# A change to a kernel

A Trainium2 kernel in raw Bass. Each change is traced through the code before it is run; then its result is given, and at the end why.

## The inputs

From the reference program:

~~~python
D_MODEL = 1024
BATCH = 1
SEQ = 256
DEPTH = 1
POOL_WIDTH = D_MODEL // 2
POOL_WINDOWS = (2, 4, 8, 16)
POOL_GROUPS = len(POOL_WINDOWS)
POOL_GROUP_DIM = POOL_WIDTH // POOL_GROUPS
HEAD_DIM = 64
ATTN_WIDTH = D_MODEL - POOL_WIDTH
ATTN_HEADS = ATTN_WIDTH // HEAD_DIM
MIX_WIDTH = POOL_WIDTH + ATTN_WIDTH
MOBA_BLOCK = 256
MOBA_TOPK = 3
Q_CHUNK = 128
ROPE_THETA = 10000.0
MEM_LEN = 256
XATTN_HEADS = 4
XATTN_HEAD_DIM = D_MODEL // XATTN_HEADS
D_FF = 2816
CONV_WIDTH = 3
EPS = 1e-6
GRID_W = 64
CTX_LEN = 256
N_HEADS = 6
QK_NOPE_DIM = 128
QK_ROPE_DIM = 64
V_HEAD_DIM = 128
Q_LORA_RANK = 384
KV_LORA_RANK = 256
MLA_WIDTH = N_HEADS * V_HEAD_DIM
FOURIER_GROUPS = 4
FOURIER_GROUP_DIM = 64
FOURIER_WIDTH = FOURIER_GROUPS * FOURIER_GROUP_DIM
MIX_WIDTH_2 = MLA_WIDTH + FOURIER_WIDTH
IN_PROJ_WIDTH = FOURIER_WIDTH + Q_LORA_RANK + KV_LORA_RANK + QK_ROPE_DIM
ROPE_BASE = 10000.0
Q_BLOCK = 128
N_EXPERTS = 32
TOP_K = 4
D_FF_2 = 1024
SWIGLU_LIMIT = 7.0
RMS_EPS = 1e-6
def setup_inputs(seed=0):
    out = dict(first_inputs(seed))
    for name, value in second_inputs(seed + 1).items():
        if name != "x":
            out[name + "_2"] = value
    return out
def setup_inputs(seed=0):
    import zlib
    import numpy as np
    out = dict(_drawn_inputs(seed))
    spreads = {}
    factors = {'q_norm_g': 2.785,
     'norm_xattn_g': 3.32,
     'xq_norm_g': 3.2,
     'conv_b': 4.195,
     'b_mod_2': 2.775,
     'norm_attn_pre_2': 3.139,
     'norm_attn_post_2': 3.244,
     'norm_ffn_post_2': 5.172,
     'norm_q_lat_2': 7.01,
     'norm_kv_lat_2': 5.187,
     'b_router_2': 3.148,
     'b_gate_2': 8.0,
     'b_up_2': 8.0,
     'b_down_2': 8.0}
    for name, (base, spread) in spreads.items():
        noise = np.random.default_rng([zlib.crc32(name.encode()), seed]).standard_normal(out[name].shape)
        drawn = base * np.exp(spread * noise) if base else spread * noise
        out[name] = __import__('jax').numpy.asarray(drawn.astype(out[name].dtype))
    for name, factor in factors.items():
        out[name] = (out[name] * factor).astype(out[name].dtype)
    return out
~~~

## The kernel

This version passes the check below. Parts that the changes do not touch are left out, as marked.

~~~python
import concourse.bass as bass
import numpy as np
from concourse import mybir
from contextlib import ExitStack
D, T, P = 1024, 256, 128
DC = D // P
RING = 12
TILES = 16
HEADS, HEAD = 8, 64
XHEADS, XHEAD = 4, 256
FF = 2816
FF_CHUNKS = FF // P
LHEADS, NOPE, ROPE, VDIM = 6, 128, 64, 128
QLAT, KVLAT, FOUR = 384, 256, 256
EXPERTS, TOPK = 32, 4
# ... lines 16 to 135 left out
GAIN_N = PARAM["mix_g"][1]
assert PARAM["mix_g"][0] == 0
def build_program(nc, input_in, mem_in, ctx_in, front_w, gate_w, up_w, down_w, table_in,
# ... lines 139 to 141 left out
    ACT, ALU, AX = mybir.ActivationFunctionType, mybir.AluOpType, mybir.AxisListType
    MUL, ADD, SUB = ALU.mult, ALU.add, ALU.subtract
    stack = ExitStack()
    with stack:
# ... lines 146 to 152 left out
        X = first[:, GAIN_N:GAIN_N + DC * T].rearrange("p (c t) -> p c t", c=DC)
# ... lines 154 to 169 left out
        stats = sb("stats", [P, 96])
# ... lines 171 to 174 left out
        ones = sb("ones", [P, P])
# ... lines 176 to 215 left out
        XTOK = X[:, :, :].rearrange("p (t a) n -> p t (a n)", t=2)
# ... lines 217 to 222 left out
        expert_act = [flat(MIX2, 4), flat(MIX2, 6)]
        gate_n, up_n = flat(SQ, 0), flat(SQ, 2)
        gate_f, up_f = gate_n, up_n
        down_n = flat(SQ, 4)
        b_down = par[:, PARAM_N - T:PARAM_N]
        table_e = flat(MIX2, 6).rearrange("p (i e) -> p i e", i=16)
        GT, GT_last = SQ[:, 7, :], CT[:, 0, :]
        gates_t = choice[:, :, :, :].rearrange("p t k e -> p (t k e)")
        logits_e = SQ[:, 0, :]
        PICKG = SQ[:, 6, :].rearrange("p (t s) -> p t s", t=2)
        spent = iter(range(SPENT_N))
        def reused(n):
            at = next(spent)
            for _ in range(n - 1):
                next(spent)
            return tab[:, at:at + n]
        router_w_at, router_g_at = reused(T), reused(T)
        router_w = router_w_at.rearrange("p (c e) -> p c e", c=DC)
        router_g = router_g_at.rearrange("p (c e) -> p c e", c=DC)
        b_gate = router_w_at.rearrange("p (e c) -> p e c", c=DC)
        b_up = router_g_at.rearrange("p (e c) -> p e c", c=DC)
        logits = reused(64).rearrange("p (t e) -> p t e", t=2)
        router_b = reused(32)
        spare = router_b
        ff_second_read = tab[:, 2 * T + 96:2 * T + 96 + 512]
        PICK = reused(T).rearrange("p (t s) -> p t s", t=2)
        picked = reused(64).rearrange("p (t e) -> p t e", t=2)
        rank = reused(64).rearrange("p (t e) -> p t e", t=2)
        counts, blocks_e, blocks_sum = reused(32), reused(32), reused(32)
        extra_f, extra_base = reused(16), reused(16)
        top_v = reused(16).rearrange("p (t k) -> p t k", t=2)
        top_f = reused(16).rearrange("p (t k) -> p t k", t=2)
        gates = ctx_rstd[:, 164:228].rearrange("p (t e) -> p t e", t=2)
        top_x = ctx_rstd[:, 228:244].rearrange("p (t k) -> p t k", t=2)
        extra_rank = ctx_rstd[:, 244:246]
        shift_e, shift_wide, shift_row = ctx_rstd[:, 160:161], ctx_rstd[:, 0:128], ctx_rstd[:, 128:160]
        stash = [flat(s, i, DC) for s, i in ((HOLD, 0), (M, 0), (VX, 0), (KX, 0), (BIG, 0), (PT, 0),
                                             (BIG, DC), (BIG, 2 * DC))]
        late_slab = stash[3:7]
        single_slab = [flat(H, 0, DC), flat(MIX, 0, DC), flat(CT, 0, DC)]
        mod_w = [flat(s, 0, DC) for s in (M, KX, PT)]
        first_mod_w = [flat(s, 0, DC) for s in (VX, KX, VX, KX, VX, H)] + [flat(BIG, DC, DC), flat(H, 0, DC)]
        def mod_home(n):
            if n < DC:
                return first_mod_w[n], 1 - n % 2, n // 2 + 1
            i = (n - DC) % 3
            return mod_w[i], i, (n - DC) // 3 + 1 + (DC // 2 if i < 2 else 0)
        mod_sum = [[flat(HOLD, 0, DC), flat(CT, 0, DC)], [flat(MIX2, 0, DC)], [flat(BIG, 2 * DC, DC)]]
        wide_gate_n, wide_gate_f = flat(M, 0, 4), flat(M, 4, 4)
        wide_up_n, wide_up_f = flat(VX, 0, 4), flat(VX, 4, 4)
        wide_sig, wide_act = wide_gate_n, wide_gate_f
        wide_down_n = wide_up_n
        bank = [stack.enter_context(nc.psum_tensor(f"bank{i}", [P, 512], F32)) for i in range(8)]
        total = bank[0:4]
        bank_gate, bank_up, bank_down, bank_turn = bank[4:8]
        logits_of = [bank_gate[:, t * P:(t + 1) * P] for t in range(2)]
        shift_at = bank_gate[:, 2 * P:2 * P + 2]
        turned_of = [bank_up[:, t * EXPERTS:(t + 1) * EXPERTS] for t in range(2)]
        rank_of_half = [bank_up[:, (2 + t) * EXPERTS:(3 + t) * EXPERTS] for t in range(2)]
        counts_at = bank_gate[:, 288:288 + EXPERTS]
        shift_row_at = bank_up[:, 5 * EXPERTS:6 * EXPERTS]
        ff_total = bank[4:8]
        score_bank = [bank[4:6], bank[6:8]]
        cross_bank = bank[4:8]
        chunk_here = [sem(f"chunk_here{i}") for i in range(RING)]
        expert_here = [sem(f"expert_here{i}") for i in range(RING)]
        refill_here = [sem(f"first_refill_here{i}") for i in range(2)]
        product_done = sem("product_done")
        evacuated = [sem(f"evacuated{i}") for i in range(4)]
        stash_here = [sem(f"stash_here{i}") for i in range(STASH)]
        single_here = [sem(f"single_here{i}") for i in range(len(SINGLES))]
        late_here = [sem(f"late_here{i}") for i in range(len(LATE))]
        s_in = {n: sem(f"loaded_{n}") for n in
                ("x0", "x1", "par", "mem", "ctx", "tab", "pool", "dft", "moe_tables", "moe_bias", "wr",
                 "mix_gain", "out_gain")}
        s_sq = sem("squares_ready")
        s_wide_sq = sem("wide_squares_ready")
        s_sum = sem("squares_added")
        s_add = sem("squares_step")
        s_mod = sem("modulation_step")
        mod_here = [sem(f"modulation_here{i}") for i in range(3)]
        s_quarter = sem("quarter_sums_ready")
        s_merge = sem("quarters_merged")
        s_row_of = sem("condition_rows_ready")
        s_q_root = sem("cross_query_roots")
        s_ff_gained = sem("first_up_input_ready")
        s_x_gained = sem("first_input_ready")
        first_here = [sem(f"first_quarter_chunk_here{i}") for i in range(2)]
        s_f_sum = sem("ff_input_summed")
        s_f_root = sem("ff_input_root")
        s_ff_first = sem("first_up_scaled")
        s_h = sem("normed_ready")
        s_wide_h = sem("wide_normed_ready")
        s_rs = sem("times_rstd_ready")
        s_mod_h = sem("modulated_ready")
        s_res = sem("residual_ready")
        s_act = sem("act_step")
        s_dve = sem("dve_step")
        s_root = sem("root_ready")
        s_soft = sem("probs_ready")
        s_exp = sem("exp_ready")
        s_max = sem("scores_ready")
        s_scored = sem("latent_scores_done")
        s_cross_scored = sem("cross_scores_done")
        s_rot = sem("rotated_ready")
        s_pooled = sem("pooled_ready")
        s_halves = sem("halves_exchanged")
        s_silu_c = sem("silu_c_ready")
        s_ff_up = sem("ff_up_done")
        s_ff_base = sem("ff_conv_base")
        s_ff_conv = sem("ff_conv_done")
        s_ff_silu = sem("ff_silu_done")
        s_ff_tap = sem("ff_tap_done")
        s_xrank = sem("extra_rank_ready")
        s_ff_act = sem("ff_act_ready")
        s_ff_down = sem("ff_down_done")
        s_ff_sums = sem("ff_sums_done")
        s_ff_seven = sem("ff_seven_product_done")
# ... lines 341 to 385 left out
        s_lt = sem("logits_turned")
# ... lines 387 to 408 left out
        def normed_chunk(eng, stage, c):
            eng.wait_ge(s_wide_h, WIDE_NORMED.index(stage) * DC + c + 1)
# ... lines 411 to 691 left out
        def _(pe):
# ... lines 693 to 717 left out
            def keep_warm(n, idle=None):
                for _ in range(n):
                    pe.matmul((idle or bank[7])[:, 0:P], ones[:, :], ones[:, :], start=True, stop=True)
            def sum_squares(name, of, ready):
                o = begin(name)
                for k in range(DC):
                    ready(k)
                    mm = pe.matmul(o[:, 0:T], ones[:, :], of[:, k, :], start=(k == 0), stop=(k == DC - 1))
# ... lines 726 to 728 left out
            def sum_added(o, of, chunks, stage):
                summed(pe, stage)
                for k in range(chunks):
                    mm = pe.matmul(o[:, 0:T], ones[:, :], of[:, k, :], start=(k == 0), stop=(k == chunks - 1))
# ... lines 733 to 785 left out
            for w in "qk":
                for j in range(2):
                    project(f"{w}{j}", (FIRST_CHUNK[w] + j) * TILES, DC, h_of,
                            ready=(lambda k: normed_chunk(pe, "x", k)) if (w, j) == ("q", 0) else None)
# ... lines 790 to 810 left out
            def head_sums(name, j, stage):
                o = begin(name)
                summed(pe, stage)
                end(pe.matmul(o[:, :], ones[:, :], SQ[:, 4 * j:4 * j + 4:2, :], start=True, stop=True))
# ... lines 815 to 877 left out
            def query_sums(j):
                summed(pe, f"xq{j}")
                o = begin(f"xqs{j}")
                for i in range(2):
                    for t in range(2):
                        mm = pe.matmul(o[:, 2 * i + t:2 * i + t + 1], SQ[:, 4 * j + 2 * i, t * P:(t + 1) * P],
                                       ones[:, 0:1], start=True, stop=True)
                end(mm)
            for j in range(4):
                if j:
                    quartered(f"xq{j}")
                else:
                    project("xq0", FIRST_CHUNK["xq"] * TILES, DC, h_of, ready=lambda k: normed_chunk(pe, "xn", k))
                    summed(pe, "xn")
                    o = begin("xn_sum")
                    for t in range(2):
                        for c in range(2):
                            mm = pe.matmul(o[:, t:t + 1], SQ[:, c, t * P:(t + 1) * P], ones[:, 0:1],
# ... lines 896 to 899 left out
            def cross_scores(h):
                normed_stage(pe, "kx1")
                read(pe, f"xq{h}")
                for t in range(2):
                    for c in range(2):
                        mm = pe.matmul(cross_bank[h][:, t * T:(t + 1) * T],
# ... lines 906 to 1000 left out
            for half in range(2):
# ... lines 1002 to 1007 left out
                if half == 0:
                    summed(pe, "f")
                    for c in range(2):
                        mm = pe.matmul(bank[4][:, 0:T], ones[:, :], SQ[:, c, :], start=(c == 0), stop=(c == 1))
# ... lines 1012 to 1016 left out
            ff_up_matmuls(1, ff_up(1, slot, here, True), lambda k: normed_chunk(pe, "f", k))
# ... lines 1018 to 1051 left out
            end(pe.matmul(o[:, :], ones[:, :], SQ[:, 0:2, :], start=True, stop=True))
# ... lines 1053 to 1056 left out
            for c in range(3):
                mm = pe.matmul(o[:, 0:T], ones[:, :], SQ[:, 4 + c, :], start=(c == 0), stop=(c == 2))
# ... lines 1059 to 1129 left out
            def residual_rows(j):
                t, half = divmod(j, 2)
                o = begin(f"xt{j}")
                for c in range(4):
                    mm = pe.transpose(o[:, c * P:(c + 1) * P], X[:, 4 * half + c, t * P:(t + 1) * P], ident)
# ... lines 1135 to 1183 left out
                for c in range(DC):
                    if c % 4 == 0:
                        read(pe, f"yt{2 * t + c // 4}")
                    q = c % 4
                    mm = pe.matmul(logits_of[t][32 * q:32 * (q + 1), :], router_g[:, c, :],
                                   YT[t][:, c * P:(c + 1) * P], start=(c < 4), stop=(c >= 4))
                mm.then_inc(s_lg, 1)
            def turn_logits(t):
                pe.wait_ge(s_lge, t + 1)
                pe.matmul(turned_of[t], logits_e[:, t * P:(t + 1) * P], const("fold"),
                          start=True, stop=True).then_inc(s_lt, 1)
            for k in range(4):
                read(pe, f"ao{k}")
            end(mix_product(begin("w2o0"), mix_of(0, 0), mix_tile(0, 0)))
            pe.wait_ge(s_in["wr"], 32)
            for c in range(DC):
                q = c % 4
                mm = pe.matmul(shift_at[32 * q:32 * (q + 1), :], router_w[:, c, :], mod[:, 3 * DC + c, :],
                               start=(c < 4), stop=(c >= 4))
            mm.then_inc(s_shift, 1)
            for k in range(4, LHEADS):
                read(pe, f"ao{k}")
            end(mix_product(begin("w2o1"), mix_of(1, 0), mix_tile(1, 0)))
            mix_sums_here(1)
            end(mix_product(begin("w2o2"), mix_s[0], mix_sum(mix_t1)))
            mix_sums_here(2)
            end(mix_product(begin("w2o3"), mix_s[1], mix_tile(0, 0)))
            pe.wait_ge(s_shift_w, 1)
            pe.matmul(shift_row_at, shift_wide, const("fold"), start=True, stop=True).then_inc(s_shift, 1)
            end(mix_product(begin("w2o4"), mix_s[3], mix_tile(1, 1)))
            mix_sums_here(3)
            end(mix_product(begin("w2o5"), mix_s[2], mix_tile(0, 1)))
            turn_rows(0)
            mix_sums_here(4)
            o = begin("w2o6")
            last = mix_of(1, 1), mix_sum(mix_t4)
            mix_product(o, *last, range(0, 2))
            router_product(0)
            mix_product(o, *last, range(2, 3))
            turn_logits(0)
            end(mix_product(o, *last, range(3, 4)))
            def gather_half(t, half):
                to = (bank_down, bank_turn)[half]
                for c in range(4):
                    at = (4 * half + c) * P
                    mm = pe.matmul(to[:, c * P:(c + 1) * P], XTOK[:, t, at:at + P], PICK[:, t, :],
                                   start=(t == 0 and c == 0), stop=(t == 1), skip_group_check=True)
                return mm
            keep_warm(8, slot_bank("gt"))
            turn_rows(1)
            pe.wait_ge(s_choice, 1)
            pe.matmul(rank_of_half[0], const("before"), picked[:, 0, :], start=True,
                      stop=True).then_inc(s_rk, 1)
            keep_warm(2, slot_bank("gt"))
# ... lines 1238 to 1252 stand in the diff
                for t in range(2):
                    for q in range(4):
                        mm = pe.matmul(o[32 * q:32 * (q + 1), t * P:(t + 1) * P], gates[:, t, :], ident,
                                       start=True, stop=True)
                end(mm)
            def sum_base():
                for name in ("w2o6", "yt2", "yt3", "gt"):
                    read(pe, name)
                pe.wait_ge(s_in["moe_tables"], 16)
                for part in range(2):
                    if part:
                        pe.wait_ge(s_base, 4)
                    for t in range(2):
                        for half in range(2):
                            q = 2 * half + part
                            of = slice(32 * q, 32 * (q + 1))
                            mm = pe.matmul(total[2 * t + half][:, part * T:(part + 1) * T],
                                           gates_t[of, t * P:(t + 1) * P], b_down[of, :],
                                           start=(part == 0), stop=True, skip_group_check=True)
                            if part == 0:
                                mm.then_inc(s_base, 1)
            def gather(g, bank_read):
                pe.wait_ge(s_picked, g + 1)
                for half, to in enumerate((bank_down, bank_gate)):
                    if half == 1:
                        bank_read()
                    for c in range(4):
                        for t in range(2):
                            at = (4 * half + c) * P
                            mm = pe.matmul(to[:, c * P:(c + 1) * P], XTOK[:, t, at:at + P],
                                           PICK[:, t, :], start=(t == 0), stop=(t == 1))
                    mm.then_inc(s_gath, 1)
            def in_ring(r, moved=None):
                slot = (r + FIRST_SLOT) % RING
                here = 16 * (r // RING + 1)
                if moved is None and r in (RING, RING + 2):
                    pe.wait_ge(refill_here[(r - RING) // 2], 16)
                elif moved is None and r in SINGLY:
                    pe.wait_ge(expert_here[slot + 1], 16)
                else:
                    pe.wait_ge(expert_here[slot - slot % 2], here if moved is None else moved + here)
                return ring[:, slot, :]
            def expert_product(to, tokens, chunks, first, turns):
                for c in chunks:
                    at = first + c
                    if turns is None and at in SINGLES:
                        pe.wait_ge(single_here[SINGLES.index(at)], 16)
                        weights = single_slab[SINGLES.index(at)]
                    elif turns is None and at in STASHED:
                        pe.wait_ge(stash_here[at - STASHED.start], 16)
                        weights = stash[at - STASHED.start]
                    elif turns is None and at in LATE:
                        pe.wait_ge(late_here[at - LATE.start], 16)
                        weights = late_slab[at - LATE.start]
# ... lines 1307 to 1328 left out
            def turn_weights():
                for t in range(2):
                    mm = pe.transpose(bank_gate[:, t * P:(t + 1) * P], PICKG[:, t, :], ident)
# ... lines 1332 to 1343 left out
            def last_down(half, chunks):
                to = (bank_up, bank_down)[half]
# ... lines 1346 to 1367 left out
            def expert(e, m, turns, first, next_pair, here=None, combined=None, later=False, base=False, final=False):
                if m == 0:
                    pe.wait_ge(s_xs, here * 2)
                expert_product(bank_gate, member(m), range(4), first, turns)
# ... lines 1372 to 1376 left out
                expert_product(bank_up, member(m), range(2), first + PART, turns)
# ... lines 1378 to 1382 left out
                expert_product(bank_up, member(m), range(2, 4), first + PART, turns)
# ... lines 1384 to 1405 left out
            for half in range(2):
                gather_half(1, half).then_inc(s_gath, 1)
            pe.wait_ge(s_counts, 1)
            for c in range(PART):
                pe.wait_ge(s_xs, c + 1)
                expert_product(bank_gate, member(0), range(c, c + 1), 0, None)
            expert_product(bank_up, member(0), range(2), PART, None)
            pe.wait_ge(s_gate_n, 1)
            turn_blocks(gate_n, s_gate_t)
            expert_product(bank_up, member(0), range(2, 4), PART, None)
# ... lines 1416 to 1438 left out
            def double_expert(e):
# ... lines 1440 to 1442 left out
                wide_product((bank_gate, bank_up), wide_tokens, first, None)
# ... lines 1444 to 1446 left out
                turn_wide(wide_gate_n, (bank_gate, bank_up), s_gate_t)
# ... lines 1448 to 1453 left out
                turn_wide(wide_up_n, (bank_turn, bank_up), s_up_t)
                combine(e)
                gather(pair_at + 1, lambda: pe.wait_ge(s_up_b, e + 1))
            def expert_after_double(e):
                first, pair_at = chunk_of(e), (e + 1) // 2
                pe.wait_ge(s_xs, 4 * pair_at + 4)
                expert_product(bank_gate, member(0), range(4), first, None)
                expert_product(bank_up, member(0), range(2), first + PART, None)
                pe.wait_ge(s_gate_n, e + 1)
                turn_blocks(gate_n, s_gate_t)
                expert_product(bank_up, member(0), range(2, 4), first + PART, None)
# ... lines 1465 to 1520 left out
            with pe.If(n > 0):
                with pe.Fori(0, n) as i:
# ... lines 1523 to 1527 left out
                    expert_product(bank_gate, member(0), range(4), EXPERT_CHUNKS - BESIDE, i)
                    expert_product(bank_up, member(0), range(2), EXPERT_CHUNKS - BESIDE + PART, i)
# ... lines 1530 to 1533 left out
                    expert_product(bank_up, member(0), range(2, 4), EXPERT_CHUNKS - BESIDE + PART, i)
# ... lines 1535 to 1537 left out
                    keep_warm(11, bank_up)
                    pe.wait_ge(s_ea, item + 1)
                    expert_product(bank_down, activated(0), range(4), EXPERT_CHUNKS - BESIDE + 2 * PART, i)
                    keep_warm(3, bank_up)
# ... lines 1542 to 1544 left out
        def _(act):
            n_act, n_sq = [0], [0]
            def step(ins):
                ins.then_inc(s_act, 1)
                n_act[0] += 1
                act.wait_ge(s_act, n_act[0])
# ... lines 1551 to 1554 left out
            def wide_squares(pair_ready, of=lambda j: X[:, 2 * j:2 * j + 2, :], to=SQ):
# ... lines 1556 to 1558 left out
            def gained_squares(ready, to, gain, done):
                for j in range(4):
                    ready(j)
                    for c in (2 * j, 2 * j + 1):
                        act.activation(to[:, c, :], X[:, c, :], ACT.Copy, scale=param(gain, c)).then_inc(done, 1)
                    act.activation(SQ[:, 2 * j:2 * j + 2, :], X[:, 2 * j:2 * j + 2, :], ACT.Square)\
# ... lines 1565 to 1578 left out
            def load_table(function):
                act.activation(stats[:, 80:81], eps[:, 0:1], function)
# ... lines 1581 to 1625 left out
            def exps(ranges, unit, at, in_, scale):
                act.wait_ge(s_max, unit + 1)
                for i, (a, b) in enumerate(ranges):
                    ins = act.activation(PR[:, at, a:b], in_[:, a:b], ACT.Exp,
                                         bias=stats[:, 2 * (unit % 8) + i:2 * (unit % 8) + i + 1],
                                         scale=scale,
                                         accum_out=stats[:, 32 + 2 * (unit % 8) + i:
# ... lines 1633 to 1667 left out
            def cross_exps(h):
                unit = HEADS + h
                act.wait_ge(s_max, unit + 1)
                for t in range(2):
                    at = 2 * (unit % 8) + t
                    ins = act.activation(PR[:, h, t * T:(t + 1) * T], cross_bank[h][:, t * T:(t + 1) * T],
                                         ACT.Exp, bias=stats[:, at:at + 1],
                                         scale=q_scale[:, 2 * h + t:2 * h + t + 1],
                                         accum_out=stats[:, 32 + at:33 + at])
# ... lines 1677 to 1823 left out
            def row_squares(of, at, half):
                return act.activation(junk[half], of, ACT.Square,
                                      accum_out=stats[:, at + half:at + half + 1])
# ... lines 1827 to 1829 left out
            def mean_base(at, base):
                step(act.activation(stats[:, base:base + 1], stats[:, at:at + 1], ACT.Identity,
                                    bias=eps[:, 0:1], scale=1.0 / D))
            def mean_root(at, base, to, done):
                act.activation(stats[:, to:to + 1], stats[:, at:at + 1], ACT.Sqrt,
                               bias=stats[:, base:base + 1], scale=1.0 / D).then_inc(done, 1)
# ... lines 1836 to 1857 left out
            def tokens(g, second=bank_gate):
# ... lines 1859 to 1868 left out
            for t in range(2):
                act.activation(top_x[:, t, 0:4], top_v[:, t, 0:4], ACT.Exp, bias=stats[:, 64 + t:65 + t],
                               scale=1.0, accum_out=stats[:, 66 + t:67 + t]).then_inc(s_gate_v, 1)
                act.wait_ge(s_gate_v, t + 1)
            def gate_and_up(item, gate_done, up_done, b, first=False):
# ... lines 1874 to 1876 left out
                act.activation(gate_n, bank_gate[:, :], ACT.Copy).then_inc(s_gate_n, 1)
# ... lines 1878 to 1882 left out
                act.activation(up_n, bank_up[:, :], ACT.Copy).then_inc(s_up_n, 1)
# ... lines 1884 to 1891 left out
            def double_expert(e):
                act.wait_ge(s_chunk, e * ITEM_CHUNKS)
                act.activation(wide_gate_n[:, 0:HALF], bank_gate[:, :], ACT.Copy)
                act.activation(wide_gate_n[:, HALF:D], bank_up[:, :], ACT.Copy).then_inc(s_gate_n, 1)
# ... lines 1896 to 1918 left out
            act.activation(down_n, bank_up[:, :], ACT.Copy).then_inc(s_down_n, 1)
# ... lines 1920 to 1931 left out
            def out_squares(t, half):
                act.activation(up_n, total[2 * t + half][:, :], ACT.Square,
                               accum_out=stats[:, 70 + 2 * t + half:71 + 2 * t + half]).then_inc(s_out_sq, 1)
# ... lines 1935 to 1944 left out
        def _(dve):
            n_dve, n_h, n_soft, n_rot = [0], [0], [0], [0]
            def step(ins, to=s_dve, n=n_dve):
                ins.then_inc(to, 1)
                n[0] += 1
                dve.wait_ge(to, n[0])
# ... lines 1951 to 1957 left out
            def norm_residual(gain, rstd):
                for c in range(DC):
                    dve.scalar_tensor_tensor(out=H[:, c, :], in0=X[:, c, :], scalar=param(gain, c),
# ... lines 1961 to 2010 left out
            step(dve.memset(ones[:, :], 1.0))
            step(dve.memset(eps[:, :], EPS))
            for j in range(4):
                dve.wait_ge(s_in[f"x{j // 2}"], 16)
                for c in (2 * j, 2 * j + 1):
                    dve.tensor_scalar(KX[:, c, :], X[:, c, :], param("mix_g", c), None, MUL)\
# ... lines 2017 to 2094 left out
            def normalise(ranges, unit, at):
                s = stats[:, 32 + 2 * (unit % 8):34 + 2 * (unit % 8)]
# ... lines 2097 to 2103 left out
            def causal_max(h):
# ... lines 2105 to 2109 left out
                dve.tensor_reduce(stats[:, 2 * h:2 * h + 1], p[:, 0:P], AX.X, ALU.max, negate=True)
                step(dve.tensor_reduce(stats[:, 2 * h + 1:2 * h + 2], p[:, P:3 * P], AX.X, ALU.max,
                                       negate=True), s_max, n_max)
# ... lines 2113 to 2149 left out
            def quarters_added(name):
                j, work = int(name[2]), quarter_work[name[:2]]
                x = wide(X, 2 * j)
# ... lines 2153 to 2159 left out
                evac(dve, dve.tensor_tensor(x[:, 3 * P:4 * P], o[:, 3 * P:4 * P], x[:, 3 * P:4 * P], ADD), name + "a")
                dve.tensor_tensor(x[:, P:3 * P], both, x[:, P:3 * P], ADD)
                step(dve.tensor_tensor(x[:, 3 * P:4 * P], both[:, 0:P], x[:, 3 * P:4 * P], ADD), s_merge, n_merge)
                full(dve, name)
                evac(dve, dve.tensor_tensor(x[:, 0:3 * P], slot_bank(name)[:, 0:3 * P], x[:, 0:3 * P], ADD), name)
            def quarters_out(name, of):
                six, o = quarter_work[quarter_stage(name)][:, 0:P], slot_bank(name + "a")
                full(dve, name + "a")
                step(dve.tensor_copy(of[:, 0:P], o[:, 0:P]), s_merge, n_merge)
                step(dve.tensor_tensor(six, o[:, P:2 * P], of[:, 0:P], ADD), s_merge, n_merge)
                step(dve.tensor_tensor(two(of[:, P:3 * P]), two(o[:, 2 * P:4 * P]), over(six, 2), ADD), s_merge, n_merge)
                evac(dve, dve.tensor_tensor(of[:, 3 * P:4 * P], o[:, 3 * P:4 * P], of[:, P:2 * P], ADD), name + "a")
                full(dve, name)
                evac(dve, dve.tensor_tensor(of[:, 0:3 * P], slot_bank(name)[:, 0:3 * P], of[:, 0:3 * P], ADD), name)
            def added(name):
                j = int(name[2])
                full(dve, name)
                evac(dve, dve.tensor_tensor(X[:, 2 * j:2 * j + 2, :], pair(slot_bank(name)),
                                            X[:, 2 * j:2 * j + 2, :], ADD), name)
            quarter_weights("wo1")
            quarter_inputs("wo", lambda: [read(dve, f"o{j}") for j in range(4)])
            quarter_weights("wo2")
            added("wo0")
            quarter_weights("wo3")
            quarters_added("wo1")
            quarters_added("wo2")
            add_squares("xn", 1)
            add_squares("xn", 2)
            quarters_added("wo3")
            quarter_weights("xq1")
            add_squares("xn", 3)
            quarter_inputs("xq", lambda: normed_chunk(dve, "xn", DC - 1))
            full(dve, "xn_sum")
            evac(dve, dve.tensor_scalar(x_mean[:, :], slot_bank("xn_sum")[:, 0:2], EPS / D, EPS * EPS,
                                        MUL, ADD), "xn_sum")
            quarter_weights("xq2")
            quarters_out("xq1", wide(QK, 2))
            quarter_weights("xq3")
            def query_mean(j):
                name = f"xqs{j}"
                full(dve, name)
                evac(dve, dve.scalar_tensor_tensor(
                    out=pair(q_scale[:, 4 * j:4 * j + 4]), in0=pair(slot_bank(name)[:, 0:4]),
                    scalar=1.0 / XHEAD, in1=over(x_mean[:, :], 2), op0=MUL, op1=ADD), name)
            def query_scale(j):
                dve.wait_ge(s_q_root, j + 1)
                step(dve.reciprocal(q_scale[:, 4 * j:4 * j + 4], q_scale[:, 4 * j:4 * j + 4]))
            squared(dve, "xq1")
            add_heads(0)
            quarters_out("xq2", wide(QK, 4))
            query_mean(0)
            query_scale(0)
            quarters_out("xq3", wide(QK, 6))
            squared(dve, "xq3")
            add_heads(1)
# ... lines 2215 to 2224 stand in the diff
                normalise(((0, T), (T, 2 * T)), HEADS + h, h)
            cross_max(0)
            query_mean(1)
            query_scale(1)
            cross_max(1)
            cross_normalise(0)
            cross_max(2)
            cross_normalise(1)
            cross_max(3)
            cross_normalise(2)
            cross_normalise(3)
            quarter_weights("xo1")
            quarter_weights("xo2")
            def ff_weight_sums(f):
                i = SEVEN.index(f)
                w, slot, here = ff_ring(f)
                t1, t2, t4 = ff_b[i % 2]
                dve.wait_ge(chunk_here[slot], here)
                if i >= 2:
                    dve.wait_ge(s_ff_up, SEVEN[i - 2] + 1)
                b00, b10, b01, b11 = [weight_part(w, k_half, half) for half in range(2) for k_half in range(2)]
                dve.tensor_tensor(t1, b01, b00, SUB).then_inc(s_ff_sums, 1)
                dve.wait_ge(s_ff_sums, WEIGHT_SUMS[f] + 1)
                dve.tensor_tensor(b01, b11, b01, SUB).then_inc(s_ff_sums, 1)
                dve.tensor_tensor(t2, b11, t1, SUB).then_inc(s_ff_sums, 1)
                dve.wait_ge(s_ff_sums, WEIGHT_SUMS[f] + 3)
                dve.tensor_tensor(t4, b10, t2, SUB).then_inc(s_ff_sums, 1)
            quarter_inputs("xo", lambda: [read(dve, f"co{h}") for h in range(4)])
            take_mod(0)
            squared(dve, "ctx")
            halve(KX, "ctx")
            added("xo0")
            quarter_weights("xo3")
            quarters_added("xo1")
            ff_weight_sums(2)
            add_squares("f", 1)
            quarters_added("xo2")
            add_squares("f", 2)
            quarters_added("xo3")
            add_squares("f", 3)
            def norm_context(j):
                if j == 0:
                    read(dve, "ctx_sum")
                    dve.wait_ge(s_in["ctx"], 16)
                    step(dve.reciprocal(ctx_rstd[:, :], ctx_rstd[:, :]))
                    for c in range(DC):
                        ins = dve.scalar_tensor_tensor(out=CT[:, c, :], in0=CT[:, c, :],
                                                       scalar=gains[:, 1, c:c + 1], in1=ctx_rstd[:, :],
                                                       op0=MUL, op1=MUL)
                    step(ins)
                elif j == 1:
                    for c in range(DC):
                        ins = dve.tensor_scalar(CT[:, c, :], CT[:, c, :], mod[:, c, 1:2], None, ADD)
                    normed(ins)
            dve.wait_ge(s_f_root, 1)
            step(dve.reciprocal(SQ[:, 0, :], SQ[:, 0, :]))
            norm_residual("ffn_g", SQ[:, 0, :])
            dve.wait_ge(s_ff_up, 1)
            dve.tensor_tensor(first_up, pair(ff_bank[0][:, :]), over(SQ[:, 0, :], 2), MUL).then_inc(s_ff_first, 1)
            def ff_taps(f, b):
                dve.wait_ge(s_ff_base, f + 1)
                for half in range(2):
                    ps, to = ff_source(f, half), ff_conv[half][b]
                    for back, taps in ((1, "conv_w1"), (2, "conv_w0")):
                        w = par[:, bass.ds(PARAM[taps][0] + half * FF_CHUNKS + f, 1)]
                        ins = dve.scalar_tensor_tensor(out=to[:, back:T], in0=ps[:, 0:T - back],
                                                       scalar=w, in1=to[:, back:T], op0=MUL, op1=ADD)
                        if half == 1 and back == 2:
                            ins.then_inc(s_ff_conv, 1)
                        else:
                            ins.then_inc(s_ff_tap, 1)
                            dve.wait_ge(s_ff_tap, f * 3 + 2 * half + back)
            def ff_gate(f, b):
                dve.wait_ge(s_ff_silu, f + 1)
                dve.wait_ge(s_ff_conv, f + 1)
# ... lines 2300 to 2305 stand in the diff
                dve.tensor_tensor(s2, s1, token_half(0, 0), SUB).then_inc(s_ff_sums, 1)
                dve.wait_ge(s_ff_sums, INPUT_SUMS + 3)
                dve.tensor_tensor(s4, token_half(1, 0), s2, SUB).then_inc(s_ff_sums, 1)
            def ff_merge(f):
                i = SEVEN.index(f)
                one, six, seventh, fifth = [ff_read[i % 2][:, j * P:(j + 1) * P] for j in range(4)]
                dve.wait_ge(s_ff_read, 3 * i + 2)
                dve.tensor_tensor(six, six, one, ADD).then_inc(s_ff_sums, 1)
                dve.wait_ge(s_ff_sums, MERGES[f] + 1)
                dve.tensor_tensor(seventh, seventh, six, ADD).then_inc(s_ff_sums, 1)
                dve.wait_ge(s_ff_sums, MERGES[f] + 2)
                dve.tensor_tensor(ff_u[i % 2][:, 3 * P:4 * P], fifth, seventh, ADD).then_inc(s_ff_sums, 1)
                dve.wait_ge(s_ff_up, f + 1)
                dve.tensor_tensor(ff_u[i % 2][:, P:3 * P].rearrange("p (c n) -> p c n", c=2),
                                  ff_bank[2 * ((f + 1) % 2) + 1][:, P:3 * P].rearrange("p (c n) -> p c n", c=2),
# ... lines 2321 to 2328 stand in the diff
            for f in range(1, FF_CHUNKS):
                if f == FF_CHUNKS - 1:
                    ff_merge(f)
                    ff_taps(f - 1, (f - 1) % 4)
                    ff_taps(f, f % 4)
                else:
                    if f - 1 in SEVEN:
                        ff_taps(f - 1, (f - 1) % 4)
                    if f in SEVEN:
                        ff_merge(f)
                    else:
                        ff_taps(f, f % 4)
                if f > 4:
                    dve.wait_ge(s_ff_down, (f - 1) // 2 - 1)
                ff_gate(f - 1, (f - 1) % 4)
                if f > 1 and f + 2 in SEVEN:
                    ff_weight_sums(f + 2)
                if f == 5:
                    norm_context(0)
                elif f == 9:
                    norm_context(1)
                for n in MODULATED_AT.get(f, ()):
                    modulate(n // DC, n % DC)
            dve.wait_ge(s_ff_down, (FF_CHUNKS - 1) // 2 - 1)
            ff_gate(FF_CHUNKS - 1, (FF_CHUNKS - 1) % 4)
            for n in MODULATED_AT[FF_CHUNKS]:
                modulate(n // DC, n % DC)
            dve.wait_ge(s_ff_down, FF_CHUNKS // 2)
            for j in range(4):
                dve.tensor_tensor(X[:, 2 * j:2 * j + 2, :], pair(ff_total[j]),
                                  X[:, 2 * j:2 * j + 2, :], ADD).then_inc(s_res, 1)
            def times_rstd(name, rs):
                read(dve, name)
                step(dve.reciprocal(rs, rs))
                for j in range(4):
                    dve.tensor_tensor(H[:, 2 * j:2 * j + 2, :], X[:, 2 * j:2 * j + 2, :], over(rs, 2),
                                      MUL).then_inc(s_rs, 1)
            for j in range(1, 4):
                add_squares("n", j)
            dve.wait_ge(s_res, 4)
            times_rstd("n_sum", MIX[:, 0, :])
            take_mod(1)
            fold(2, "apost", 2, 0, False, s_gains)
            take_mod(2)
            fold(3, "fpre", 4, 0, True)
            fold(4, "fpost", 5, 0, False, s_gains)
            quarter_weights("xrq")
            quarter_inputs("in2", lambda: modulated_chunk(dve, "n", DC - 1))
            quarter_weights("xql")
            squared(dve, "kv")
            dve.tensor_tensor(SQ[:, 0:2, :], SQ[:, 0:2, :], SQ[:, 2:4, :], ADD).then_inc(s_sum, 1)
            quarters_out("xrq", first_latents)
            quarter_weights("xfo")
            read(dve, "kvs")
            rs = SQ[:, 0:2, :]
# ... lines 2384 to 2399 left out
            def latent_max(h, t):
                for i in range(2):
# ... lines 2402 to 2404 left out
                    step(dve.tensor_reduce(stats[:, at:at + 1], score_bank[t][i][:, :], AX.X, ALU.max,
                                           negate=True))
                    step(dve.tensor_scalar(stats[:, at:at + 1], stats[:, at:at + 1],
# ... lines 2408 to 2468 left out
            def rstd(at, root_done, t):
                dve.wait_ge(root_done, t + 1)
                return dve.reciprocal(stats[:, at:at + 1], stats[:, at:at + 1])
            def new_rows(t):
                step(rstd(74 + t, s_mix_root, t))
                for half in range(2):
                    at = slice(half * HALF, (half + 1) * HALF)
                    dve.scalar_tensor_tensor(out=XTOK[:, t, at], in0=XTOK[:, t, at],
                                             scalar=stats[:, 74 + t:75 + t], in1=RTOK[:, t, at],
# ... lines 2478 to 2487 left out
            def top_logits(t):
                dve.wait_ge(s_lt, t + 1)
                step(dve.scalar_tensor_tensor(out=logits[:, t, :], in0=turned_of[t],
                                              scalar=stats[:, 82 + t:83 + t], in1=shift_row,
# ... lines 2492 to 2498 left out
            def sum_choice(t):
                step(dve.tensor_reduce(picked[:, t, :], choice[:, t, :, :].rearrange("p k e -> p e k"),
                                       AX.X, ADD), s_choice, n_choice)
                step(dve.tensor_scalar(rank[:, t, :], picked[:, t, :], -UNPICKED, UNPICKED, MUL, ADD))
            def place_choice(t):
                dve.wait_ge(s_rk, t + 1)
                step(dve.tensor_tensor(rank[:, t, :], rank_of_half[t], rank[:, t, :], ADD))
            n_choice = [0]
            def pick_half(t, ranks):
                for m, rank_of in enumerate(ranks):
                    ins = dve.tensor_scalar(PICK[:, t, m * SLOTS:(m + 1) * SLOTS], iota[:, 0:SLOTS],
                                            rank_of(t), stats[:, 82 + t:83 + t], ALU.is_equal, MUL)
# ... lines 2511 to 2524 left out
            dve.tensor_scalar(shift_wide, ones[:, :], shift_e, None, MUL).then_inc(s_shift_w, 1)
# ... lines 2526 to 2569 left out
            for t in range(2):
                ins = dve.tensor_scalar(stats[:, 64 + t:65 + t], top_v[:, t, 0:1], -1.0, None, MUL)
            step(ins, s_router, n_router)
            dve.wait_ge(s_rk, 3)
            dve.tensor_copy(counts, counts_at).then_inc(s_counts, 1)
# ... lines 2575 to 2601 left out
            def weights_turned(item, GT=GT):
                dve.wait_ge(s_gt, item + 1)
                dve.tensor_copy(GT, bank_gate[:, 0:T]).then_inc(s_gtev, 1)
# ... lines 2605 to 2611 left out
            def pick_wide(e):
                for t in range(2):
                    ins = dve.tensor_scalar(PICK[:, t, :], const("slots"), rank[:, t, bass.ds(e, 1)],
                                            stats[:, 82 + t:83 + t], ALU.is_equal, MUL)
# ... lines 2616 to 2623 left out
            def double_expert(item, e):
                dve.wait_ge(s_gate_t, item + 1)
                add_bias(wide_gate_f, (bank_gate, bank_up), b_gate, e, s_gate_b)
# ... lines 2627 to 2634 left out
                add_bias(wide_up_f, (bank_turn, bank_up), b_up, e, s_up_b)
# ... lines 2636 to 2644 left out
            for t in range(2):
                dve.wait_ge(s_gate_v, t + 1)
                step(dve.reciprocal(stats[:, 68 + t:69 + t], stats[:, 66 + t:67 + t]))
                step(dve.tensor_tensor(choice[:, t, :, :], choice[:, t, :, :],
                                       bcast(top_x[:, t, 0:TOPK], E), MUL))
                step(dve.tensor_reduce(gates[:, t, :], choice[:, t, :, :].rearrange("p k e -> p e k"),
                                       AX.X, ADD))
                ins = dve.tensor_scalar(gates[:, t, :], gates[:, t, :], stats[:, 68 + t:69 + t], None, MUL)
# ... lines 2653 to 2681 left out
            step(dve.tensor_reduce(extra_f, table_e, AX.X, ADD))
            step(dve.tensor_copy(extra_e[:, :], extra_f))
            step(dve.tensor_tensor(table_e, table_e, over(blocks_e, 16), MUL))
            step(dve.tensor_reduce(extra_base, table_e, AX.X, ADD))
# ... lines 2686 to 2735 left out
            def mean_base(t):
                dve.wait_ge(s_out_sq, t + 1)
                dve.tensor_scalar(stats[:, 84 + t:85 + t], stats[:, 70 + 2 * t:71 + 2 * t], 1.0 / D, EPS,
                                  MUL, ADD).then_inc(s_out_base, 1)
            def final(t):
                step(rstd(74 + t, s_root, t))
                for half in range(2):
                    at = slice(half * HALF, (half + 1) * HALF)
                    dve.scalar_tensor_tensor(out=UTOK[:, t, at], in0=UTOK[:, t, at],
                                             scalar=stats[:, 74 + t:75 + t], in1=XTOK[:, t, at],
# ... lines 2746 to 2758 left out
        at, n = TABLE[name]
# ... lines 2760 to 2816 left out
    both = lambda n: up[:, n].reshape(-1, P, P)
# ... lines 2818 to 2842 left out
        at, n = PARAM[name]
# ... lines 2844 to 2861 left out
        at = 64 * (g % 2)
# ... lines 2863 to 2893 left out
~~~

## The check

Each version is built for the chip and then run in the instruction-level simulator with its race detector on. The run must end, and the outputs must be finite and agree with the reference within bounds. A version can fail by a data race, a semaphore race, a deadlock, NaN or inf, wrong values, a read of memory that it has not written, or a refusal by the build. The simulator fills memory that was never written with NaN and refuses most reads of bytes that still belong to an earlier tile. The race detector takes semaphore waits and drains, with what follows from them, as order. Queue order serves between TensorE's matmuls and transposes, except in the row-tile case below; on another engine it does not order a compute instruction's write after an earlier compute instruction's read, whatever the distance. It also counts as data races, when nothing orders them, two engines on one PSUM bank and 32-partition quadrant, reads included; two matmuls from different row tiles of one tiling mode into one bank and quadrant; and two Pool instructions in which different Q7 cores both read or both write the same 16 partitions, the cores being counted from each operand's start partition. A wait on an engine's compute instruction covers its earlier compute instructions. Most reads of SBUF or PSUM bytes last written under another tensor's name are refused, padding included.

## Change 1, to the kernel above

~~~diff
--- before.py
+++ after.py
@@ -1238,15 +1238,15 @@
             router_product(1)
             keep_warm(1, slot_bank("gt"))
             turn_logits(1)
+            pe.matmul(rank_of_half[1], ones[:, :], picked[:, 0, :], start=True, stop=False)
+            pe.matmul(counts_at, ones[:, :], picked[:, 0, :], start=True, stop=False)
             pe.wait_ge(s_pick0, 1)
             gather_half(0, 0)
+            gather_half(0, 1)
             pe.wait_ge(s_choice, 2)
-            pe.matmul(rank_of_half[1], ones[:, :], picked[:, 0, :], start=True, stop=False)
             pe.matmul(rank_of_half[1], const("before"), picked[:, 1, :], start=False,
                       stop=True).then_inc(s_rk, 1)
-            pe.matmul(counts_at, ones[:, :], picked[:, 0, :], start=True, stop=False)
             pe.matmul(counts_at, ones[:, :], picked[:, 1, :], start=False, stop=True).then_inc(s_rk, 1)
-            gather_half(0, 1)
             def turn_gates():
                 pe.wait_ge(s_router, 2)
                 o = begin("gt")
@@ -2215,10 +2215,9 @@
             def cross_max(h):
                 at = 2 * ((HEADS + h) % 8)
                 dve.wait_ge(s_cross_scored, h + 1)
-                for i in range(2):
-                    step(dve.tensor_reduce(stats[:, at + i:at + i + 1], cross_bank[h][:, i * T:(i + 1) * T],
-                                           AX.X, ALU.max, negate=True))
                 s = stats[:, at:at + 2]
+                step(dve.tensor_reduce(s, cross_bank[h][:, :].rearrange("p (t n) -> p t n", t=2),
+                                       AX.X, ALU.max, negate=True))
                 step(dve.tensor_tensor(s, s, q_scale[:, 2 * h:2 * h + 2], MUL), s_max, n_max)
             def cross_normalise(h):
                 dve.wait_ge(s_exp, HEADS + h + 1)
@@ -2300,6 +2299,7 @@
                 dve.tensor_tensor(ff_act[b], ff_conv[0][b], ff_conv[1][b], MUL).then_inc(s_ff_act, 1)
             def ff_input_sums():
                 s1, s2, s3, s4 = ff_a
+                normed_chunk(dve, "f", DC - 1)
                 dve.tensor_tensor(s1, token_half(0, 1), token_half(1, 1), ADD).then_inc(s_ff_sums, 1)
                 dve.tensor_tensor(s3, token_half(0, 0), token_half(0, 1), SUB).then_inc(s_ff_sums, 1)
                 dve.wait_ge(s_ff_sums, INPUT_SUMS + 1)
@@ -2321,8 +2321,8 @@
                                   over(six, 2), ADD).then_inc(s_ff_sums, 1)
                 dve.wait_ge(s_ff_sums, MERGES[f] + 4)
                 dve.wait_ge(s_ff_read, 3 * i + 3)
+            ff_input_sums()
             ff_taps(0, 0)
-            ff_input_sums()
             ff_weight_sums(3)
             fold(0, "apre", 1, 0, True)
             fold(1, "apre", 1, 1, True)
~~~

### Trace

1. The hunks in order.
 - PE router tail: the opening matmuls of `rank_of_half[1]` (`bank_up` columns 96:128, bank 5) and `counts_at` (`bank_gate` columns 288:320, bank 4) move ahead of the waits `s_pick0 >= 1` and `s_choice >= 2`. `gather_half(0, 1)` (bank 7) moves ahead of `s_choice >= 2`.
 - `cross_max`: two reduces become one over `cross_bank[h]` viewed as [P, 2, 256], output `stats[:, at:at+2]`, with one fewer `s_dve` step per head.
 - `ff_input_sums`: gains `normed_chunk(dve, "f", DC - 1)`, a wait on `s_wide_h`.
 - The call of `ff_input_sums()` moves before `ff_taps(0, 0)`.

2. Do the moved openings read written data? Both use `ones` and `picked[:, 0, :]`. `pe.wait_ge(s_choice, 1)` stands before the `rank_of_half[0]` matmul, and the increment sits on the reduce that writes `picked[:, 0, :]`. The concurrent DVE write for t=1 goes to `picked[:, 1, :]`, which is disjoint. The inputs are sound.

3. Do the accumulation groups survive? After the two starts, `gather_half(0, 0)` writes `bank_down` (bank 6) and `gather_half(0, 1)` writes `bank_turn` (bank 7). Neither start can clear bits in banks 4 or 5. The closings with `start=False` then add `picked[:, 1, :]` terms. The counts start in bank 4 does not touch the rank group in bank 5. The sums keep their values.

4. Does `gather_half(0, 1)` miss anything by leaving its old place? It needs `PICK[:, 0, :]` and `XTOK[:, 0, ...]`, the same operands that `gather_half(0, 0)` uses after `s_pick0 >= 1`, and it is the earliest writer of bank 7 for this gather. `keep_warm` here names `slot_bank("gt")`, so the default bank 7 is not involved. The later `gather_half(1, half)` has `start=False` and still follows it. No new gap is printed.

5. Who else uses bank 5 while the moved rank opening runs? The PE order is now `turn_logits(1)`, then at once `pe.matmul(rank_of_half[1], ones, picked[:, 0, :], start=True, ...)`. `turn_logits(1)` writes `turned_of[1]`, which is `bank_up[:, 32:64]`, and increments `s_lt` to 2. On DVE, `top_logits(1)` does `dve.wait_ge(s_lt, 2)` and then reads `in0=turned_of[1]` with `scalar_tensor_tensor`. Both cover 128 partitions of bank 5, hence all four quadrants. Columns 32:64 and 96:128 are disjoint, but the Trainium skill's PSUM page makes bank × quadrant the unit of collision, not the address.

6. Does any wait order that read against that write? The read starts after `s_lt` = 2. The opening matmul has no wait between it and `turn_logits(1)`, so it cannot follow the read by any semaphore. It could precede the read only if DVE waited for something later than the matmul. The `s_lt` increment is attached to the preceding matmul, so the wait does not cover the opening. Previously `pe.wait_ge(s_choice, 2)` closed this: the t=1 choice is formed from `logits[:, 1, :]`, which `top_logits(1)` produces. That wait now stands below the opening. The pair is unordered.

7. A second reader in the same bank is `place_choice(0)`, which reads `rank_of_half[0]` after `s_rk >= 1`. The old guard was `s_pick0 >= 1`, since the pick uses that rank. Whether `s_lge >= 2` covers this read depends on lines left out, but step 6 does not need it.

8. `counts_at` in bank 4: `logits_of[1]` lies in the same bank. `turn_logits(1)` waits for `s_lge >= 2` and consumes `logits_e`, the evacuated copy, so that read of bank 4 is done. The `shift_at` reader precedes through `s_shift_w`. No fault is visible there.

9. `cross_max`: h=0 gives at=0, h=3 gives at=6. The view covers 512 fp32, one bank, with the inner axis of 256 reduced, giving [P, 2], the two columns as before. One PSUM input is legal on DVE, and `step` waits before `s` is read by the multiply. `s_max` still rises once per head. The count `n_dve` adjusts itself.

10. `ff_input_sums`: H is written by `norm_residual`, earlier on DVE, and the new wait covers its last chunk. PE uses the same stage "f", so the index exists. The order of `s_ff_sums` increments stays `ff_weight_sums(2)`, inputs, `ff_weight_sums(3)`, because `ff_taps` raises only `s_ff_tap` and `s_ff_conv`. The bytes behind `ff_a` are defined in left-out lines, so their earlier readers are not judged.

11. Weighing: the arithmetic holds and no wait cycle appears. The certain fault is the PE write of `rank_of_half[1]` beside the DVE read of `turned_of[1]` in bank 5, unordered whatever the schedule. The forecast is a data race reported as a PSUM bank conflict.

Verdict before the run: it fails with a data race (chance of passing: 5 in 100).

### Result

The version failed with a data race.

~~~text
PsumBankConflict: PSUM bank conflict (core 0): DVE READ(bank5) and the earlier PE WRITE(bank5) both use PSUM bank 5, partitions 0-31, and nothing orders them: the earlier instruction is PE instruction #1851 and engine DVE is only synchronized with PE instructions through #1850.
Prior Instruction I-3533 :  PE Matmult out=[dt.float32@bank5_set+96:[[512, 128], [1, 32]]] in=[dt.float32@tab_set+864:[[1828, 128], [1, 32]], dt.float32@ones_set:[[128, 128], [1, 128]]] start_tensor_calc=True stop_tensor_calc=False tile_size=(128, 128) tile_position=(0, 0) 
Current Instruction I-8945 : DVE TensorScalarPtr wait:S[logits_turned]>=2 out=[dt.float32@tab_set+544:[[1828, 128], [1, 32]]] in=[dt.float32@bank5_set+32:[[512, 128], [1, 32]], dt.float32@stats_set+83:[[96, 128], [1, 1]], dt.float32@ctx_rstd_set+128:[[256, 128], [1, 32]]] op0=AluOpType.mult reverse0=False op1=AluOpType.add reverse1=False apply_transpose=False is_tensor_scalar_addr=False is_scalar_tensor_tensor=True is_tensor_tensor_scan=False negate_second_output=False  update:S[dve_step]++1
~~~

## Trying a fix

Steps 5 and 6 found it: PE #1851, I-3533, is the `rank_of_half[1]` opening; DVE I-8945 reads `turned_of[1]` in bank 5, synchronised only through #1850, `turn_logits(1)`. The fix puts the opening back after `s_choice >= 2`; `counts_at` and `gather_half(0, 1)` can stay early.

~~~diff
--- before.py
+++ after.py
@@ -1239,5 +1239,4 @@
             keep_warm(1, slot_bank("gt"))
             turn_logits(1)
-            pe.matmul(rank_of_half[1], ones[:, :], picked[:, 0, :], start=True, stop=False)
             pe.matmul(counts_at, ones[:, :], picked[:, 0, :], start=True, stop=False)
             pe.wait_ge(s_pick0, 1)
@@ -1245,4 +1244,5 @@
             gather_half(0, 1)
             pe.wait_ge(s_choice, 2)
+            pe.matmul(rank_of_half[1], ones[:, :], picked[:, 0, :], start=True, stop=False)
             pe.matmul(rank_of_half[1], const("before"), picked[:, 1, :], start=False,
                       stop=True).then_inc(s_rk, 1)
~~~

After `s_choice >= 2` the t=1 choice exists, so the read of `turned_of[1]` is finished, and `s_pick0 >= 1` still stands above the opening for the rank read of half 0. The matmul count and sums are unchanged. The remaining risk is the early `counts_at` in bank 4 or `gather_half(0, 1)` in bank 7 meeting a reader in left-out lines; `s_lge >= 2` likely covers bank 4. Chance of passing: 88 in 100.

The patched version passed the check.

The run confirms the order: the patched version passes, though it was not run on a chip. The patch cures the race and adds no wait. It gives up the early `rank_of_half[1]` opening; the early `counts_at` opening and `gather_half(0, 1)` remain, passing together but not tested alone. The forecast's step from `s_choice >= 2` to a finished read rests on left-out lines between `top_logits(1)` and `sum_choice(1)`. The opening went back below both `s_pick0 >= 1` and `s_choice >= 2`, so the run does not show which of the two waits orders the read, nor that the opening must follow the second one.

## Why change 1 failed

By the Trainium skill's PSUM page, engines must be kept apart by bank × 32-partition quadrant, so disjoint columns are no protection. Before the change the waits for the first pick and the second choice both stood between `turn_logits(1)` and the opening, and at least one of them ordered the read ahead of it, through left-out lines. The page reports such an overlap as `PSUM_COLLISION`, with mostly wrong data read. A chip is therefore exposed; whether these two short accesses overlap in time is not run.

The trace in hindsight. Steps 5 and 6 decided it and hold: the neighbouring matmul's increment could not vouch for the opening behind it.

Step 7 left open whether `s_lge >= 2` covers the read of `rank_of_half[0]`. The message does not name that pair, and the patched version puts the opening back below both `s_pick0 >= 1` and `s_choice >= 2`. Step 8 rests on left-out lines for the `s_lge` evacuation and the `shift_at` reader; the patched version still opens `counts_at` early in bank 4, and the check accepts it. It also passes with the `cross_max` and `ff_input_sums` edits of steps 9 and 10, including the unseen bytes behind `ff_a`.

To carry over. When a matmul that writes PSUM is hoisted above a wait, list every other engine's read or write of that bank and quadrant, including those of other columns, and check that a remaining wait orders each one before the matmul or after it. A semaphore raised by the preceding matmul does not cover the hoisted one.
